# A change to a kernel

A Trainium2 kernel in Tile for eight cores. Each change is traced through the code before it is run; then its result is given, and at the end why.

## The inputs

From the reference program:

~~~python
D_MODEL = 1024
BATCH = 1
SEQ = 512
DEPTH = 1
HEAD_DIM = 64
D_MIX = D_MODEL
D_MOBA = D_MIX // 2
D_RET = D_MIX - D_MOBA
N_HEADS_MOBA = D_MOBA // HEAD_DIM
N_HEADS_RET = D_RET // HEAD_DIM
N_PROJ = 3 * D_MOBA + 4 * D_RET
MOBA_BLOCK = 256
MOBA_TOPK = 3
Q_BLOCK = 128
RET_CHUNK = 256
REL_BUCKETS = 32
REL_MAX_DIST = 128
ROPE_BASE = 10000.0
D_FF = ((8 * D_MODEL // 3 + 255) // 256) * 256
CONV_WIDTH = 3
EPS = 1e-6
NEG = -1e30
kernel_name = 'hybrid_moba_retention_block'
_drawn_inputs = setup_float32
def setup_float32(seed: int = 0) -> dict:
    key = jax.random.key(0)
    ks = jax.random.split(key, 12)
    L = DEPTH
    def nrm(k, shape, scale):
        return jax.random.normal(k, shape, jnp.float32) * scale
    return {
        'x': nrm(ks[0], (BATCH, SEQ, D_MODEL), 1.0),
        'norm_mix_pre': 1.0 + nrm(ks[1], (L, D_MODEL), 0.05),
        'w_in': nrm(ks[2], (L, D_MODEL, N_PROJ), D_MODEL ** -0.5),
        'rel_bias': nrm(ks[3], (REL_BUCKETS, N_HEADS_MOBA), 0.5),
        'w_out': nrm(ks[4], (L, D_MIX, D_MODEL), D_MIX ** -0.5),
        'norm_mix_post': 1.0 + nrm(ks[5], (L, D_MODEL), 0.05),
        'norm_ffn_pre': 1.0 + nrm(ks[6], (L, D_MODEL), 0.05),
        'w_up': nrm(ks[7], (L, D_MODEL, 2 * D_FF), D_MODEL ** -0.5),
        'conv_w': nrm(ks[8], (L, CONV_WIDTH, 2 * D_FF), CONV_WIDTH ** -0.5),
        'conv_b': nrm(ks[9], (L, 2 * D_FF), 0.02),
        'w_down': nrm(ks[10], (L, D_FF, D_MODEL), D_FF ** -0.5),
        'norm_ffn_post': 1.0 + nrm(ks[11], (L, D_MODEL), 0.05),
    }
def setup_float32(seed=0):
    import zlib
    import numpy as np
    out = dict(_drawn_inputs(seed))
    spreads = {}
    factors = {'conv_b': 3.396}
    for name, (base, spread) in spreads.items():
        noise = np.random.default_rng([zlib.crc32(name.encode()), seed]).standard_normal(out[name].shape)
        drawn = base * np.exp(spread * noise) if base else spread * noise
        out[name] = __import__('jax').numpy.asarray(drawn.astype(out[name].dtype))
    for name, factor in factors.items():
        out[name] = (out[name] * factor).astype(out[name].dtype)
    return out
def setup_inputs():
    return {k: jnp.asarray(v).astype(jnp.bfloat16) for k, v in setup_float32(0).items()}
~~~

## The kernel

This version passes the check below.

~~~python
import math
import ml_dtypes
import numpy as np
import concourse.bass as bass
from concourse import mybir
A = mybir.AluOpType
F = mybir.ActivationFunctionType
AX = mybir.AxisListType
BF = mybir.dt.bfloat16
F32 = mybir.dt.float32
E = mybir.EngineType
GROUPS = [list(range(8))]
EPS = 1e-6
MT = (128, 128, 96)
def input_shard_spec():
    return {"rel_bias": (None, ("core_a", "core_b", "hbm"))}
def _consts():
    bf = ml_dtypes.bfloat16
    n = np.arange(512)
    nf = np.maximum(n, 1).astype(np.float32)
    large = 16 + (np.log(nf / np.float32(16)) / np.float32(math.log(8.0)) * np.float32(16)).astype(np.int32)
    bucket = np.where(n < 16, n, np.minimum(large, 31))
    onehot = np.zeros((33, 640), np.float32)
    for u in range(640):
        onehot[bucket[511 - u] if u <= 511 else 32, u] = 1.0
    inv = np.float32(10000.0) ** (-np.arange(0, 64, 2, dtype=np.float32) / np.float32(64))
    ang = np.arange(512, dtype=np.float32)[None, :] * inv[:, None].astype(np.float32)
    cos, sin = np.cos(ang).astype(np.float64), np.sin(ang).astype(np.float64)
    tab = np.zeros((8, 128, 1024))
    for h in range(8):
        lg = math.log(1.0 - 2.0 ** (-5.0 - h))
        qd = np.exp((n - 256) * lg)[None, :]
        kd = np.exp((256 - n) * lg)[None, :] / 8
        tab[h, :, :512] = np.concatenate([cos * qd, cos * qd, cos * kd, cos * kd], 0)
        tab[h, :, 512:] = np.concatenate([sin * qd, sin * qd, sin * kd, sin * kd], 0)
    rot = np.zeros((128, 128), np.float32)
    for b in (0, 64):
        for m in range(32):
            rot[b + m + 32, b + m] = -1.0
            rot[b + m, b + m + 32] = 1.0
    ident = np.eye(128, dtype=np.float32)
    flip = ident[::-1].copy()
    p = np.arange(128)
    mask = (p[None, :] >= p[:, None]).astype(np.float32)
    quad = (p[:, None] % 32 == p[None, :] % 32).astype(np.float32)
    sel = (np.arange(4)[:, None] == p[None, :] // 32).astype(np.float32)
    mats = np.concatenate([ident, flip, rot, mask], 1)
    return mats.astype(bf), onehot.astype(bf), tab.astype(bf), quad, sel.astype(bf)
def kernel(tc, ins, outs):
    nc = tc.nc
    out = outs[0]
    x = ins["x"][0]
    w_in, w_out, w_up, w_down = ins["w_in"][0], ins["w_out"][0], ins["w_up"][0], ins["w_down"][0]
    mats_np, onehot_np, tab_np, quad_np, sel_np = _consts()
    mats_d = nc.inline_tensor(mats_np, name="mats")
    onehot_d = nc.inline_tensor(onehot_np, name="onehot")
    tab_d = nc.inline_tensor(tab_np, name="tabs")
    quad_d = nc.inline_tensor(quad_np, name="quadm")
    sel_d = nc.inline_tensor(sel_np, name="selm")
    r_dram = nc.dram_tensor("r_scratch", [640], BF)
    pid = nc.sync.partition_id()
    pidg = nc.gpsimd.partition_id()
    with tc.sbuf_pool(name="sb", bufs=1) as sb, tc.psum_pool(name="pt", bufs=2) as ppt, tc.psum_pool(name="pm", bufs=6) as ppm:
        def S(shape, dt, name):
            return sb.tile(shape, dt, name=name)
        def MM():
            return ppm.tile([128, 512], F32, name="mm")
        def TP():
            return ppt.tile([128, 1024], BF, name="tp")
        def load(eng, dst, s):
            eng.dma_start(out=dst, in_=s)
        bulk = []
        def bulk_load(dst, s):
            d = nc.sync.dma_start(out=dst, in_=s)
            if len(bulk) >= 3:
                tc.add_manual_dep(d.ins, bulk[-3].ins.name, mybir.DependencyInfo(mybir.DependencyClass.Sync, mybir.DependencyReason.SCHED_ONLY))
            bulk.append(d)
        start = tc.manual_schedule(engines={E.PE, E.Activation, E.DVE, E.SP, E.Pool})
        start.__enter__()
        mats = S([128, 512], BF, "mats")
        nc.scalar.dma_start(out=mats[:], in_=mats_d[:])
        oneh = S([33, 640], BF, "oneh")
        nc.scalar.dma_start(out=oneh[:], in_=onehot_d[:])
        nc.scalar.preload_act_table_set("natural_log_exp_and_others")
        ident, flip, rot, cmask = (mats[:, 128 * i:128 * i + 128] for i in range(4))
        wz = S([128, 512], BF, "wz")
        nc.vector.memset(wz[:], 0.0)
        rb = S([33, 1], BF, "rb")
        nc.vector.memset(rb[:], -1e30)
        eps = S([128, 1], F32, "eps")
        nc.vector.memset(eps[:], EPS)
        prow = S([8, 128], BF, "prow")
        xs = []
        for i in range(4):
            t = S([128, 1024], BF, f"xs{i}")
            load(nc.sync, t[:], x[i * 128:(i + 1) * 128, :])
            xs.append(t)
            if i == 0:
                load(nc.sync, prow[:], ins["norm_mix_pre"][0].rearrange("(k p) -> k p", p=128))
            if i == 1:
                load(nc.sync, rb[0:32, :], ins["rel_bias"][:, :])
        win = S([128, 8, 7, 64], BF, "win")
        wiv = w_in.rearrange("(k p) (g c) -> p k g c", p=128, c=512)
        for k in range(8):
            load(nc.sync, win[:, k], wiv[:, k, :, bass.ds(pid * 64, 64)])
        tab = S([128, 1024], BF, "tab")
        load(nc.sync, tab[:], tab_d[:][bass.ds(pid, 1)].rearrange("o p f -> (o p) f"))
        hb = S([128, 512], BF, "hb")
        base = r_dram[:]
        hb_src = bass.AP(base.tensor, base.offset, [[1, 128], [1, 512]])
        def rsqrt(dst, src, tmp):
            nc.scalar.activation(tmp, src, F.Ln, bias=eps[:])
            nc.scalar.activation(dst, tmp, F.Exp, scale=-0.5)
        def warm(n, ps=None):
            ps = MM() if ps is None else ps
            for _ in range(n):
                nc.tensor.matmul(ps[:], lhsT=wz[:, 0:128], rhs=wz[:], start=True, stop=True)
        warm(6)
        pc = TP()
        nc.tensor.transpose(pc[:, 0:8], prow[:], ident[0:8, 0:8])
        gcol = S([128, 16], F32, "gcol")
        nc.vector.tensor_copy(out=gcol[:, 0:8], in_=pc[:, 0:8])
        gb = S([128, 8, 128], BF, "gb")
        nc.gpsimd.tensor_copy(out=gb[:], in_=gcol[:, 0:8].unsqueeze(2).to_broadcast([128, 8, 128]))
        quad = S([128, 128], F32, "quad")
        load(nc.gpsimd, quad[:], quad_d[:])
        sel = S([4, 128], BF, "sel")
        load(nc.gpsimd, sel[:], sel_d[:])
        gp = S([4, 2, 256], BF, "gp")
        load(nc.gpsimd, gp[:, 0], ins["norm_mix_post"][0].rearrange("(q c) -> q c", q=4))
        load(nc.gpsimd, gp[:, 1], ins["norm_ffn_post"][0].rearrange("(q c) -> q c", q=4))
        xres = S([128, 2, 256], BF, "xres")
        xv = x.rearrange("(h s) (q c) -> q s h c", h=2, q=4)
        for q in range(4):
            load(nc.gpsimd, xres[32 * q:32 * q + 32], xv[q][bass.ds(pidg * 32, 32)])
        prow2 = S([8, 128], BF, "prow2")
        load(nc.gpsimd, prow2[:], ins["norm_ffn_pre"][0].rearrange("(k p) -> k p", p=128))
        cwrow = S([4, 2, 352], BF, "cwrow")
        cwv = ins["conv_w"][0].rearrange("j (g n) -> j g n", g=2)
        cbv = ins["conv_b"].rearrange("j (g n) -> j g n", g=2)
        load(nc.gpsimd, cwrow[0:3], cwv[:, :, bass.ds(pidg * 352, 352)])
        load(nc.gpsimd, cwrow[3:4], cbv[:, :, bass.ds(pidg * 352, 352)])
        hT0 = S([128, 8, 512], BF, "hT0")
        ssq = S([128, 4], F32, "ssq")
        lnv = S([128, 4], F32, "lnv")
        rstd = S([128, 4], F32, "rstd")
        junk = S([128, 1024], BF, "junk")
        def norm_x(h):
            for i in (2 * h, 2 * h + 1):
                nc.scalar.activation(junk[:], xs[i][:], F.Square, scale=1.0 / 32, accum_out=ssq[:, i:i + 1])
            rsqrt(rstd[:, 2 * h:2 * h + 2], ssq[:, 2 * h:2 * h + 2], lnv[:, 2 * h:2 * h + 2])
            for i in (2 * h, 2 * h + 1):
                nc.vector.tensor_scalar(out=xs[i][:], in0=xs[i][:], scalar1=rstd[:, i:i + 1], scalar2=None, op0=A.mult)
        def trans_x(*tiles):
            for i in tiles:
                tp = TP()
                for k in range(8):
                    nc.tensor.transpose(tp[:, k * 128:(k + 1) * 128], xs[i][:, k * 128:(k + 1) * 128], ident)
                nc.vector.tensor_tensor(out=hT0[:, :, i * 128:(i + 1) * 128], in0=tp[:].rearrange("p (k s) -> p k s", k=8), in1=gb[:], op=A.mult)
        Tp = [None, None]
        VG = [None, None]
        def proj(h, ks):
            if Tp[h] is None:
                Tp[h], VG[h] = MM(), MM()
            hs_ = slice(256 * h, 256 * h + 256)
            for k in ks:
                st, sp = k == 0, k == 7
                nc.tensor.matmul(Tp[h][:, 256:512], lhsT=win[:, k, 3:5, :], rhs=hT0[:, k, hs_], start=st, stop=sp, skip_group_check=True)
                nc.tensor.matmul(Tp[h][:, 0:256], lhsT=win[:, k, 0:2, :], rhs=hT0[:, k, hs_], start=False, stop=sp, skip_group_check=True)
                for ii in range(2):
                    i = 2 * h + ii
                    lh = hT0[:, k, i * 128:(i + 1) * 128]
                    nc.tensor.matmul(VG[h][:, ii * 192:ii * 192 + 64], lhsT=lh, rhs=win[:, k, 2, :], start=st and ii == 0, stop=sp, skip_group_check=True)
                    nc.tensor.matmul(VG[h][:, ii * 192 + 64:ii * 192 + 192], lhsT=lh, rhs=win[:, k, 5:7, :], start=False, stop=sp, skip_group_check=True)
        qm, km = S([128, 512], BF, "qm"), S([128, 512], BF, "km")
        qr, kr = S([128, 512], BF, "qr"), S([128, 512], BF, "kr")
        for w in (qm, km, qr, kr):
            nc.gpsimd.memset(w[64:128, :], 0.0)
        vv = S([128, 4, 128], BF, "vv")
        mx, sm, ri = S([128, 4], F32, "mx"), S([128, 4], F32, "sm"), S([128, 4], F32, "ri")
        mv = S([128, 4], F32, "mv")
        lny, ry = S([128, 4], F32, "lny"), S([128, 4], F32, "ry")
        sil = S([128, 4, 64], F32, "sil")
        yn = S([128, 4, 64], BF, "yn")
        yR = [S([128, 8, 32], BF, f"yR{h}") for h in range(2)]
        a_mark = {}
        def scores(sp, c0, i, start):
            n = 128 * (i + 1)
            nc.tensor.matmul(sp[:, c0:c0 + n], lhsT=flip, rhs=hb[:, 512 - n:512], start=start, stop=False, skip_group_check=True)
            nc.tensor.matmul(sp[:, c0:c0 + n], lhsT=qm[:, i * 128:(i + 1) * 128], rhs=km[:, 0:n], start=False, stop=True, skip_group_check=True)
            return sp[:, c0:c0 + n]
        def transP(i, P, eng):
            n = 128 * (i + 1)
            tp = TP()
            for j in range(i + 1):
                a_mark[f"PT{i // 2}"] = nc.tensor.transpose(tp[:, j * 128:(j + 1) * 128], P[:, j * 128:(j + 1) * 128], ident)
            PT = S([128, n], BF, f"PT{i}")
            if eng == "a":
                nc.scalar.activation(PT[:], tp[:, 0:n], F.Copy)
            else:
                nc.vector.tensor_copy(out=PT[:], in_=tp[:, 0:n])
            return PT
        def attention(h):
            hs_ = slice(256 * h, 256 * h + 256)
            i0, i2 = 2 * h, slice(2 * h, 2 * h + 2)
            T, V = Tp[h], VG[h]
            V3 = V[:, 0:384].rearrange("p (i c) -> p i c", i=2)
            raw = S([128, 256], BF, f"raw{h}")
            nc.scalar.activation(raw[:], T[:, 256:512], F.Copy)
            nc.scalar.activation(qm[0:64, hs_], T[0:64, 0:256], F.Copy, scale=0.125)
            yield "raw"
            gc, e = S([128, 2, 64], F32, f"gc{h}"), S([128, 2, 64], F32, f"ge{h}")
            nc.vector.tensor_scalar(out=gc[:], in0=V3[:, :, 128:192], scalar1=-80.0, scalar2=None, op0=A.max)
            nc.scalar.activation(e[:], gc[:], F.Exp, scale=-1.0)
            nc.scalar.activation(e[:], e[:], F.Ln, bias=1.0)
            nc.scalar.activation(e[:], e[:], F.Exp, scale=-1.0)
            nc.gpsimd.tensor_tensor(out=sil[:, i2], in0=gc[:], in1=e[:], op=A.mult)
            yield "gate"
            m1, m2 = S([128, 256], BF, f"m1{h}"), S([128, 256], BF, f"m2{h}")
            nc.vector.tensor_tensor(out=m1[:], in0=raw[:], in1=tab[:, 256 * h:256 * h + 256], op=A.mult)
            sw = MM()
            nc.tensor.matmul(sw[:, 0:256], lhsT=rot, rhs=raw[:], start=True, stop=True)
            nc.vector.tensor_tensor(out=m2[:], in0=sw[:, 0:256], in1=tab[:, 512 + 256 * h:768 + 256 * h], op=A.mult)
            nc.vector.tensor_tensor(out=qr[0:64, hs_], in0=m1[0:64], in1=m2[0:64], op=A.add)
            nc.vector.tensor_tensor(out=kr[0:64, hs_], in0=m1[64:128], in1=m2[64:128], op=A.add)
            vs = S([128, 2], F32, f"vs{h}")
            nc.vector.tensor_reduce(out=vs[:], in_=V3[:, :, 64:128], axis=AX.X, op=A.add)
            nc.vector.tensor_copy(out=vv[:, i2, 0:64], in_=V3[:, :, 0:64])
            nc.vector.scalar_tensor_tensor(out=vv[:, i2, 64:128], in0=vs[:].unsqueeze(2).to_broadcast([128, 2, 64]), scalar=-1.0 / 64, in1=V3[:, :, 64:128], op0=A.mult, op1=A.add)
            nc.vector.tensor_copy(out=km[0:64, hs_], in_=T[64:128, 0:256])
            yield "rot"
            at = S([128, 4, 256], BF, f"at{h}")
            aps = [MM() for _ in range(h + 1)]
            for j in list(range(2 * h, 2 * h + 2)) + list(range(2 * h)):
                off = 128 if j == 2 * h + 1 else 0
                c0 = 256 * (j % 2) + off
                nc.tensor.matmul(aps[j // 2][:, c0:256 * (j % 2) + 256], lhsT=kr[:, j * 128:(j + 1) * 128], rhs=qr[:, 256 * h + off:256 * h + 256], start=j % 2 == 0, stop=True, skip_group_check=True)
            j = 2 * h
            nc.vector.tensor_tensor(out=at[:, j, 0:128], in0=aps[h][:, 0:128], in1=cmask, op=A.mult)
            nc.vector.tensor_tensor(out=at[:, j + 1, 128:256], in0=aps[h][:, 384:512], in1=cmask, op=A.mult)
            nc.scalar.activation(at[:, j, 128:256], aps[h][:, 128:256], F.Copy)
            if h:
                nc.scalar.activation(at[:, 0:2, :], aps[0][:].rearrange("p (j c) -> p j c", j=2), F.Copy)
            yield "A"
            s0t = MM()
            s0 = scores(s0t, 0, i0, True)
            s1 = scores(s0t, 128, i0 + 1, False) if h == 0 else scores(MM(), 0, i0 + 1, True)
            yield "S"
            nc.vector.tensor_reduce(out=mx[:, i0:i0 + 1], in_=s0, axis=AX.X, op=A.max, negate=True)
            nc.vector.tensor_reduce(out=mx[:, i0 + 1:i0 + 2], in_=s1, axis=AX.X, op=A.max, negate=True)
            yield "max"
            P0 = S([128, 128 * (i0 + 1)], BF, f"P{i0}")
            nc.scalar.activation(P0[:], s0, F.Exp, bias=mx[:, i0:i0 + 1], accum_out=sm[:, i0:i0 + 1])
            yield "P0"
            YO = MM()
            Yv = YO[:, 0:128].rearrange("p (i c) -> p i c", i=2)
            Ov = s0t[:, 384:512].rearrange("p (i c) -> p i c", i=2)
            for ii in range(2):
                i = 2 * h + ii
                for j in range(i + 1):
                    nc.tensor.matmul(Yv[:, ii], lhsT=at[:, j, ii * 128:ii * 128 + 128], rhs=vv[:, j, 64:128], start=ii == 0 and j == 0, stop=j == i, skip_group_check=True)
            for ii in range(2):
                nc.scalar.activation(yn[:, i0 + ii], Yv[:, ii], F.Square, scale=0.125, accum_out=mv[:, i0 + ii:i0 + ii + 1])
            yield "Y"
            P1 = S([128, 128 * (i0 + 2)], BF, f"P{i0 + 1}")
            nc.scalar.activation(P1[:], s1, F.Exp, bias=mx[:, i0 + 1:i0 + 2], accum_out=sm[:, i0 + 1:i0 + 2])
            yield "P1"
            rsqrt(ry[:, i2], mv[:, i2], lny[:, i2])
            yield "ry"
            PT0 = transP(i0, P0, "v")
            yield "T0"
            PT1 = transP(i0 + 1, P1, "v")
            yield "T1"
            ycat = S([128, 2, 128], BF, f"ycat{h}")
            for ii in range(2):
                nc.vector.scalar_tensor_tensor(out=ycat[:, ii, 64:128], in0=Yv[:, ii], scalar=ry[:, i0 + ii:i0 + ii + 1], in1=sil[:, i0 + ii], op0=A.mult, op1=A.mult)
            yield "yr"
            for ii, PT in ((0, PT0), (1, PT1)):
                i = 2 * h + ii
                for j in range(i + 1):
                    nc.tensor.matmul(Ov[:, ii], lhsT=PT[:, j * 128:(j + 1) * 128], rhs=vv[:, j, 0:64], start=ii == 0 and j == 0, stop=j == i, skip_group_check=True)
            nc.vector.reciprocal(out=ri[:, i2], in_=sm[:, i2])
            nc.vector.tensor_tensor(out=ycat[:, :, 0:64], in0=Ov, in1=ri[:, i2].unsqueeze(2).to_broadcast([128, 2, 64]), op=A.mult)
            yield "PV"
            yT = S([128, 8, 32], BF, f"yT{h}")
            tp = TP()
            for ii in range(2):
                nc.tensor.transpose(tp[:, ii * 128:(ii + 1) * 128], ycat[:, ii, :], ident)
            nc.vector.tensor_copy(out=yT[:].rearrange("p a b -> p (a b)"), in_=tp[:, 0:256])
            a2a(yR[h][:], yT[:])
            yield "send"
        n_coll = [0]
        def stream():
            n_coll[0] += 1
            return f"s{n_coll[0]}"
        def a2a(dst, src):
            with tc.collective(replica_groups=GROUPS, stream=stream(), shared_outs=[dst], sems=1) as cc:
                (r,) = cc.sems
                inc = cc.remote_dma_broadcast_einops(dst, src, remote_sem=r, rearrange="R p S f -> S p R f")
                cc.wait_inc(r, inc, acquire=[dst])
        def gather(dst, src):
            with tc.collective(replica_groups=GROUPS, stream=stream(), shared_outs=[dst], sems=1) as cc:
                (r,) = cc.sems
                inc = cc.remote_dma_broadcast_einops(dst, src, remote_sem=r, repeat="R p f -> S p R f")
                cc.wait_inc(r, inc, acquire=[dst])
        cw = S([128, 6, 4], F32, "cw")
        gpb = S([128, 2, 256], BF, "gpb")
        halo = S([128, 6, 2], F32, "halo")
        def params():
            pc2 = TP()
            nc.tensor.transpose(pc2[:, 32:40], prow2[:], ident[0:8, 0:8])
            nc.vector.tensor_copy(out=gcol[:, 8:16], in_=pc2[:, 32:40])
            for g in range(2):
                for t in range(3):
                    nc.tensor.transpose(pc2[0:MT[t], (g * 3 + t) * 4:(g * 3 + t) * 4 + 4], cwrow[:, g, 128 * t:128 * t + MT[t]], ident[0:4, 0:4])
            for g in range(2):
                nc.vector.tensor_copy(out=cw[:, g * 3:g * 3 + 2, :], in_=pc2[:, g * 12:g * 12 + 8].rearrange("p (t j) -> p t j", j=4))
                nc.vector.tensor_copy(out=cw[0:96, g * 3 + 2, :], in_=pc2[0:96, g * 12 + 8:g * 12 + 12])
            gpp = MM()
            nc.tensor.matmul(gpp[:], lhsT=sel[:], rhs=gp[:].rearrange("q a c -> q (a c)"), start=True, stop=True)
            nc.scalar.activation(gpb[:], gpp[:].rearrange("p (a c) -> p a c", a=2), F.Copy)
            nc.vector.memset(halo[:], 0.0)
        x2 = [S([128, 256], F32, f"x2{h}") for h in range(2)]
        hT = [S([128, 8, 256], BF, f"hT{h}") for h in range(2)]
        def sq(src, name):
            q = S([128, 1], F32, name + "q")
            j = S([128, 256], BF, name + "j")
            nc.scalar.activation(j[:], src, F.Square, scale=1.0 / 32, accum_out=q[:])
            return q
        def tot(q):
            pp = MM()
            nc.tensor.matmul(pp[:, 0:1], lhsT=quad[:], rhs=q[:], start=True, stop=True, skip_group_check=True)
            return pp
        def rs(pp, name):
            ln, r = S([128, 1], F32, name + "l"), S([128, 1], F32, name + "r")
            rsqrt(r[:], pp[:, 0:1], ln[:])
            return r
        def wout(h):
            z = MM()
            for k in range(8):
                for q in range(4):
                    nc.tensor.matmul(z[32 * q:32 * q + 32, 0:256], lhsT=yR[h][:, k, :], rhs=wo[:, k, 256 * q:256 * q + 256], start=k == 0, stop=k == 7, tile_position=(0, 32 * q))
            yield "z"
            zt = S([128, 256], F32, f"zt{h}")
            q1 = sq(z[:, 0:256], f"n1{h}")
            nc.vector.tensor_tensor(out=zt[:], in0=z[:, 0:256], in1=gpb[:, 0], op=A.mult)
            yield "n1s"
            p1 = tot(q1)
            yield "n1p"
            r1 = rs(p1, f"n1{h}")
            nc.vector.scalar_tensor_tensor(out=x2[h][:], in0=zt[:], scalar=r1[:], in1=xres[:, h], op0=A.mult, op1=A.add)
            yield "n1"
            q2 = sq(x2[h][:], f"n2{h}")
            yield "n2s"
            p2 = tot(q2)
            yield "n2p"
            r2 = rs(p2, f"n2{h}")
            hn = S([128, 256], BF, f"hn{h}")
            nc.vector.tensor_scalar(out=hn[:], in0=x2[h][:], scalar1=r2[:], scalar2=None, op0=A.mult)
            yield "n2"
            tp = TP()
            for c in range(2):
                nc.tensor.transpose(tp[:, c * 128:(c + 1) * 128], hn[:, c * 128:(c + 1) * 128], ident)
            hs = S([128, 8, 32], BF, f"hs{h}")
            nc.vector.tensor_tensor(
                out=hs[:].rearrange("p (q c) r -> p c q r", c=2),
                in0=tp[:, 0:256].rearrange("p (c q r) -> p c q r", c=2, q=4),
                in1=gcol[:, 8:16].rearrange("p (q c) -> p c q", c=2).unsqueeze(3).to_broadcast([128, 2, 4, 32]), op=A.mult)
            gather(hT[h][:], hs[:].rearrange("p k r -> p (k r)"))
            yield "hs"
        fs = [[None] * 3, [None] * 3]
        cv = {}
        def up(h, t, g):
            M = MT[t]
            ps = MM()
            hv = hT[h][:].rearrange("p R (k r) -> p R k r", k=8)
            for k in range(8):
                nc.tensor.matmul(ps[0:M, 2:258].rearrange("p (R r) -> p R r", R=8), lhsT=wup[:, k, g, 128 * t:128 * t + M], rhs=hv[:, :, k, :], start=k == 0, stop=k == 7)
            gi = g * 3 + t
            c = cw[0:M, gi, :]
            u = S([128, 256], F32, f"u{h}{t}{g}")
            nc.scalar.activation(ps[0:M, 0:2], halo[0:M, gi], F.Copy)
            nc.scalar.activation(u[0:M, :], ps[0:M, 2:258], F.Identity, bias=c[:, 3:4], scale=c[:, 2:3])
            if h == 0:
                nc.scalar.activation(halo[0:M, gi], ps[0:M, 256:258], F.Copy)
            nc.vector.scalar_tensor_tensor(out=u[0:M, :], in0=ps[0:M, 1:257], scalar=c[:, 1:2], in1=u[0:M, :], op0=A.mult, op1=A.add)
            uo = u if g == 0 else S([128, 256], BF, f"ub{h}{t}")
            nc.vector.scalar_tensor_tensor(out=uo[0:M, :], in0=ps[0:M, 0:256], scalar=c[:, 0:1], in1=u[0:M, :], op0=A.mult, op1=A.add)
            cv[h, t, g] = uo
        fT = {(h, t): S([128, 256], BF, f"f{h}{t}") for h in range(2) for t in range(3)}
        for h in range(2):
            nc.gpsimd.memset(fT[h, 2][MT[2]:128, :], 0.0)
        def act(h, t):
            M = MT[t]
            ga = S([128, 256], BF, f"ga{h}{t}")
            nc.scalar.activation(ga[0:M, :], cv[h, t, 0][0:M, :], F.Gelu_apprx_tanh)
            f = fT[h, t]
            nc.vector.tensor_tensor(out=f[0:M, :], in0=ga[0:M, :], in1=cv[h, t, 1][0:M, :], op=A.mult)
            fR = S([128, 8, 32], BF, f"fR{h}{t}")
            a2a(fR[:], f[:].rearrange("p (R r) -> p R r", R=8))
            fs[h][t] = fR
        def down(h, t, y2):
            for R in range(8):
                for q in range(4):
                    nc.tensor.matmul(y2[32 * q:32 * q + 32, 0:256], lhsT=fs[h][t][0:MT[t], R, :], rhs=wd[t][0:MT[t], R, 256 * q:256 * q + 256], start=t == 0 and R == 0, stop=t == 2 and R == 7, tile_position=(0, 32 * q))
        oR = [S([128, 8, 256], BF, f"oR{h}") for h in range(2)]
        f0o = [None, None]
        def finish(h, y2):
            q3 = sq(y2[:, 0:256], f"n3{h}")
            yt = S([128, 256], F32, f"yt{h}")
            nc.vector.tensor_tensor(out=yt[:], in0=y2[:, 0:256], in1=gpb[:, 1], op=A.mult)
            yield "s"
            r3 = rs(tot(q3), f"n3{h}")
            o = S([128, 256], BF, f"o{h}")
            nc.vector.scalar_tensor_tensor(out=o[:], in0=yt[:], scalar=r3[:], in1=x2[h][:], op0=A.mult, op1=A.add)
            f0o[h] = o
            yield "o"
        def store(h):
            ov = out[0].rearrange("(h R r) (q c) -> h q r R c", h=2, R=8, q=4)
            for q in range(4):
                eng = nc.sync if h == 0 or q % 2 == 0 else nc.scalar
                eng.dma_start(out=ov[h, q], in_=oR[h][32 * q:32 * q + 32])
        norm_x(0)
        warm(5)
        trans_x(0, 1)
        norm_x(1)
        rrow = S([1, 640], BF, "rrow")
        for c in range(2):
            rp = MM()
            nc.tensor.matmul(rp[0:1, 0:320], lhsT=rb[:], rhs=oneh[:, c * 320:(c + 1) * 320], start=True, stop=True)
            nc.scalar.activation(rrow[:, c * 320:(c + 1) * 320], rp[0:1, 0:320], F.Copy)
        nc.scalar.dma_start(out=r_dram[:].rearrange("(o n) -> o n", o=1), in_=rrow[:])
        nc.sync.dma_start(out=hb[:], in_=hb_src)
        wo = S([128, 8, 1024], BF, "wo")
        wov = w_out.rearrange("(h r p) d -> h p r d", p=64, h=2)
        for c in range(4):
            for h in range(2):
                load(nc.sync, wo[64 * h:64 * h + 64, 2 * c:2 * c + 2], wov[h][:, 2 * c:2 * c + 2])
        wup = S([128, 8, 2, 352], BF, "wup")
        wuv = w_up.rearrange("(k p) (g n) -> p k g n", p=128, g=2)
        for kk in range(4):
            for g in range(2):
                bulk_load(wup[:, 2 * kk:2 * kk + 2, g], wuv[:, 2 * kk:2 * kk + 2, g, bass.ds(pid * 352, 352)])
        wd = []
        for t in range(3):
            w = S([128, 8, 1024], BF, f"wd{t}")
            for R in range(8):
                bulk_load(w[0:MT[t], R], w_down[352 * R + 128 * t:352 * R + 128 * t + MT[t], :])
            wd.append(w)
        proj(0, range(0, 4))
        trans_x(2, 3)
        proj(0, range(4, 8))
        Tp[1], VG[1] = MM(), MM()
        start.__exit__(None, None, None)
        end = tc.manual_schedule(engines={E.PE, E.Activation, E.DVE, E.SP})
        end.__enter__()
        a0, a1 = attention(0), attention(1)
        w0, w1 = wout(0), wout(1)
        def go(g, *names):
            for n in names:
                got = next(g)
                assert got == n, (got, n)
        go(a0, "raw", "gate", "rot")
        proj(1, range(0, 3))
        go(a0, "A", "S", "max", "P0", "Y")
        proj(1, range(3, 5))
        go(a0, "P1", "ry", "T0")
        proj(1, range(5, 6))
        go(a0, "T1")
        proj(1, range(6, 7))
        go(a0, "yr", "PV")
        proj(1, range(7, 8))
        go(a0, "send")
        wt = MM()
        go(a1, "raw", "gate")
        warm(2, wt)
        params()
        go(a1, "rot")
        warm(2, wt)
        go(w0, "z")
        go(a1, "A", "S")
        go(w0, "n1s", "n1p")
        warm(3, wt)
        go(a1, "max")
        go(w0, "n1")
        go(a1, "P0")
        go(w0, "n2s", "n2p")
        go(a1, "Y")
        warm(2, wt)
        go(w0, "n2")
        go(a1, "P1")
        go(w0, "hs")
        go(a1, "ry", "T0", "T1", "yr")
        warm(2, wt)
        go(a1, "PV", "send")
        warm(6, wt)
        up(0, 0, 0)
        go(w1, "z", "n1s")
        up(0, 0, 1)
        go(w1, "n1p", "n1", "n2s")
        up(0, 1, 0)
        go(w1, "n2p", "n2")
        up(0, 1, 1)
        go(w1, "hs")
        nc.scalar.preload_act_table_set("gelu_apprx_tanh_and_others")
        act(0, 0)
        act(0, 1)
        for h, t in ((0, 2), (1, 0), (1, 1), (1, 2)):
            up(h, t, 0)
            up(h, t, 1)
            act(h, t)
        nc.scalar.preload_act_table_set("natural_log_exp_and_others")
        y0, y1 = MM(), MM()
        for t in range(3):
            down(0, t, y0)
        f0, f1 = finish(0, y0), finish(1, y1)
        go(f0, "s")
        down(1, 0, y1)
        go(f0, "o")
        gather(oR[0][:], f0o[0][:])
        store(0)
        down(1, 1, y1)
        down(1, 2, y1)
        go(f1, "s", "o")
        gather(oR[1][:], f0o[1][:])
        store(1)
        end.__exit__(None, None, None)
~~~

## The check

Each version is built for the chip and then run in the instruction-level simulator with its race detector on. The run must end, and the outputs must be finite and agree with the reference within bounds. A version can fail by a data race, a semaphore race, a deadlock, NaN or inf, wrong values, a read of memory that it has not written, or a refusal by the build. The simulator fills memory that was never written with NaN and refuses most reads of bytes that still belong to an earlier tile. Tile gives a tile its slot at its first write; tiles of one tag take their slots in the order in which the code first writes them, while other ready work may be reordered; a deadlock over slots is found when the kernel is built.

## Change 1, to the kernel above

~~~diff
--- before.py
+++ after.py
@@ -31,8 +31,11 @@
         lg = math.log(1.0 - 2.0 ** (-5.0 - h))
         qd = np.exp((n - 256) * lg)[None, :]
         kd = np.exp((256 - n) * lg)[None, :] / 8
-        tab[h, :, :512] = np.concatenate([cos * qd, cos * qd, cos * kd, cos * kd], 0)
-        tab[h, :, 512:] = np.concatenate([sin * qd, sin * qd, sin * kd, sin * kd], 0)
+        tc_ = np.concatenate([cos * qd, cos * qd, cos * kd, cos * kd], 0)
+        ts_ = np.concatenate([sin * qd, sin * qd, sin * kd, sin * kd], 0)
+        for b in range(2):
+            tab[h, :, 512 * b:512 * b + 256] = tc_[:, 256 * b:256 * b + 256]
+            tab[h, :, 512 * b + 256:512 * b + 512] = ts_[:, 256 * b:256 * b + 256]
     rot = np.zeros((128, 128), np.float32)
     for b in (0, 64):
         for m in range(32):
@@ -78,33 +81,32 @@
         start = tc.manual_schedule(engines={E.PE, E.Activation, E.DVE, E.SP, E.Pool})
         start.__enter__()
         mats = S([128, 512], BF, "mats")
-        nc.scalar.dma_start(out=mats[:], in_=mats_d[:])
         oneh = S([33, 640], BF, "oneh")
-        nc.scalar.dma_start(out=oneh[:], in_=onehot_d[:])
+        xs = [S([128, 1024], BF, f"xs{i}") for i in range(4)]
+        prow = S([8, 128], BF, "prow")
+        rb = S([33, 1], BF, "rb")
+        nc.scalar.dma_start(out=xs[1][:], in_=x[128:256, :])
         nc.scalar.preload_act_table_set("natural_log_exp_and_others")
         ident, flip, rot, cmask = (mats[:, 128 * i:128 * i + 128] for i in range(4))
         wz = S([128, 512], BF, "wz")
         nc.vector.memset(wz[:], 0.0)
-        rb = S([33, 1], BF, "rb")
         nc.vector.memset(rb[:], -1e30)
         eps = S([128, 1], F32, "eps")
         nc.vector.memset(eps[:], EPS)
-        prow = S([8, 128], BF, "prow")
-        xs = []
-        for i in range(4):
-            t = S([128, 1024], BF, f"xs{i}")
-            load(nc.sync, t[:], x[i * 128:(i + 1) * 128, :])
-            xs.append(t)
-            if i == 0:
-                load(nc.sync, prow[:], ins["norm_mix_pre"][0].rearrange("(k p) -> k p", p=128))
-            if i == 1:
-                load(nc.sync, rb[0:32, :], ins["rel_bias"][:, :])
+        load(nc.sync, xs[0][:], x[0:128, :])
+        load(nc.sync, mats[:], mats_d[:])
+        load(nc.gpsimd, prow[:], ins["norm_mix_pre"][0].rearrange("(k p) -> k p", p=128))
+        load(nc.gpsimd, rb[0:32, :], ins["rel_bias"][:, :])
+        load(nc.gpsimd, oneh[:], onehot_d[:])
         win = S([128, 8, 7, 64], BF, "win")
         wiv = w_in.rearrange("(k p) (g c) -> p k g c", p=128, c=512)
         for k in range(8):
             load(nc.sync, win[:, k], wiv[:, k, :, bass.ds(pid * 64, 64)])
-        tab = S([128, 1024], BF, "tab")
-        load(nc.sync, tab[:], tab_d[:][bass.ds(pid, 1)].rearrange("o p f -> (o p) f"))
+        tab = S([128, 2, 512], BF, "tab")
+        tabv = tab_d[:][bass.ds(pid, 1)].rearrange("o p (h f) -> (o p) h f", h=2)
+        load(nc.sync, tab[:, 0], tabv[:, 0])
+        for i in (2, 3):
+            load(nc.sync, xs[i][:], x[i * 128:(i + 1) * 128, :])
         hb = S([128, 512], BF, "hb")
         base = r_dram[:]
         hb_src = bass.AP(base.tensor, base.offset, [[1, 128], [1, 512]])
@@ -145,12 +147,12 @@
         lnv = S([128, 4], F32, "lnv")
         rstd = S([128, 4], F32, "rstd")
         junk = S([128, 1024], BF, "junk")
-        def norm_x(h):
-            for i in (2 * h, 2 * h + 1):
-                nc.scalar.activation(junk[:], xs[i][:], F.Square, scale=1.0 / 32, accum_out=ssq[:, i:i + 1])
+        def sqx(i):
+            nc.scalar.activation(junk[:], xs[i][:], F.Square, scale=1.0 / 32, accum_out=ssq[:, i:i + 1])
+        def rsx(h):
             rsqrt(rstd[:, 2 * h:2 * h + 2], ssq[:, 2 * h:2 * h + 2], lnv[:, 2 * h:2 * h + 2])
-            for i in (2 * h, 2 * h + 1):
-                nc.vector.tensor_scalar(out=xs[i][:], in0=xs[i][:], scalar1=rstd[:, i:i + 1], scalar2=None, op0=A.mult)
+        def scx(i):
+            nc.vector.tensor_scalar(out=xs[i][:], in0=xs[i][:], scalar1=rstd[:, i:i + 1], scalar2=None, op0=A.mult)
         def trans_x(*tiles):
             for i in tiles:
                 tp = TP()
@@ -217,10 +219,10 @@
             nc.gpsimd.tensor_tensor(out=sil[:, i2], in0=gc[:], in1=e[:], op=A.mult)
             yield "gate"
             m1, m2 = S([128, 256], BF, f"m1{h}"), S([128, 256], BF, f"m2{h}")
-            nc.vector.tensor_tensor(out=m1[:], in0=raw[:], in1=tab[:, 256 * h:256 * h + 256], op=A.mult)
+            nc.vector.tensor_tensor(out=m1[:], in0=raw[:], in1=tab[:, h, 0:256], op=A.mult)
             sw = MM()
             nc.tensor.matmul(sw[:, 0:256], lhsT=rot, rhs=raw[:], start=True, stop=True)
-            nc.vector.tensor_tensor(out=m2[:], in0=sw[:, 0:256], in1=tab[:, 512 + 256 * h:768 + 256 * h], op=A.mult)
+            nc.vector.tensor_tensor(out=m2[:], in0=sw[:, 0:256], in1=tab[:, h, 256:512], op=A.mult)
             nc.vector.tensor_tensor(out=qr[0:64, hs_], in0=m1[0:64], in1=m2[0:64], op=A.add)
             nc.vector.tensor_tensor(out=kr[0:64, hs_], in0=m1[64:128], in1=m2[64:128], op=A.add)
             vs = S([128, 2], F32, f"vs{h}")
@@ -420,17 +422,21 @@
             for q in range(4):
                 eng = nc.sync if h == 0 or q % 2 == 0 else nc.scalar
                 eng.dma_start(out=ov[h, q], in_=oR[h][32 * q:32 * q + 32])
-        norm_x(0)
-        warm(5)
-        trans_x(0, 1)
-        norm_x(1)
         rrow = S([1, 640], BF, "rrow")
         for c in range(2):
             rp = MM()
             nc.tensor.matmul(rp[0:1, 0:320], lhsT=rb[:], rhs=oneh[:, c * 320:(c + 1) * 320], start=True, stop=True)
-            nc.scalar.activation(rrow[:, c * 320:(c + 1) * 320], rp[0:1, 0:320], F.Copy)
+            nc.vector.tensor_copy(out=rrow[:, c * 320:(c + 1) * 320], in_=rp[0:1, 0:320])
+        sqx(0)
+        sqx(1)
+        rsx(0)
+        scx(0)
+        scx(1)
         nc.scalar.dma_start(out=r_dram[:].rearrange("(o n) -> o n", o=1), in_=rrow[:])
+        warm(4)
+        trans_x(0, 1)
         nc.sync.dma_start(out=hb[:], in_=hb_src)
+        load(nc.sync, tab[:, 1], tabv[:, 1])
         wo = S([128, 8, 1024], BF, "wo")
         wov = w_out.rearrange("(h r p) d -> h p r d", p=64, h=2)
         for c in range(4):
@@ -447,9 +453,7 @@
             for R in range(8):
                 bulk_load(w[0:MT[t], R], w_down[352 * R + 128 * t:352 * R + 128 * t + MT[t], :])
             wd.append(w)
-        proj(0, range(0, 4))
-        trans_x(2, 3)
-        proj(0, range(4, 8))
+        proj(0, range(0, 8))
         Tp[1], VG[1] = MM(), MM()
         start.__exit__(None, None, None)
         end = tc.manual_schedule(engines={E.PE, E.Activation, E.DVE, E.SP})
@@ -461,39 +465,40 @@
                 got = next(g)
                 assert got == n, (got, n)
         go(a0, "raw", "gate", "rot")
-        proj(1, range(0, 3))
-        go(a0, "A", "S", "max", "P0", "Y")
-        proj(1, range(3, 5))
-        go(a0, "P1", "ry", "T0")
-        proj(1, range(5, 6))
-        go(a0, "T1")
-        proj(1, range(6, 7))
-        go(a0, "yr", "PV")
-        proj(1, range(7, 8))
+        sqx(2)
+        go(a0, "A")
+        sqx(3)
+        go(a0, "S", "max")
+        rsx(1)
+        go(a0, "P0")
+        scx(2)
+        scx(3)
+        go(a0, "Y", "P1", "ry", "T0")
+        trans_x(2)
+        go(a0, "T1", "yr")
+        trans_x(3)
+        go(a0, "PV")
+        proj(1, range(0, 2))
         go(a0, "send")
+        proj(1, range(2, 8))
         wt = MM()
         go(a1, "raw", "gate")
+        params()
+        go(w0, "z", "n1s")
+        go(a1, "rot")
+        go(w0, "n1p", "n1")
         warm(2, wt)
-        params()
-        go(a1, "rot")
+        go(a1, "A")
+        go(w0, "n2s", "n2p")
+        go(a1, "S")
+        go(w0, "n2")
+        go(a1, "max", "P0")
         warm(2, wt)
-        go(w0, "z")
-        go(a1, "A", "S")
-        go(w0, "n1s", "n1p")
-        warm(3, wt)
-        go(a1, "max")
-        go(w0, "n1")
-        go(a1, "P0")
-        go(w0, "n2s", "n2p")
-        go(a1, "Y")
-        warm(2, wt)
-        go(w0, "n2")
-        go(a1, "P1")
         go(w0, "hs")
-        go(a1, "ry", "T0", "T1", "yr")
+        go(a1, "Y", "P1", "ry", "T0", "T1", "yr")
         warm(2, wt)
         go(a1, "PV", "send")
-        warm(6, wt)
+        warm(2, wt)
         up(0, 0, 0)
         go(w1, "z", "n1s")
         up(0, 0, 1)
~~~

### Trace

1. The diff, hunk by hunk.
 - `_consts`: `tab` columns are regrouped per half `b` into 256 of cos, then 256 of sin.
 - Opening loads: `xs[1]` moves to the ACT queue, `mats` to SP, and `prow`, `rb`, `oneh` to Pool. `tab` becomes [128, 2, 512] in two loads, and xs2/xs3 load after `win`.
 - `norm_x` splits into `sqx`, `rsx`, `scx`, on the same `junk`, `ssq`, `lnv`, `rstd`.
 - `attention`: `tab` indices change.
 - Prologue: `rrow` is evacuated by DVE, norms reordered, `warm(4)`, `tab[:, 1]` loaded after `hb`. `proj(0)` runs whole; xs2/xs3 work leaves the prologue.
 - Epilogue order: `sqx/rsx/scx/trans_x` for 2 and 3 are woven into a0, `proj(1)` comes after PV, `params` and w0 come earlier, and warm counts change. Tags `mm` (6 slots) and `tp` (2).

2. Table values. For b=0, DRAM columns 0:256 are cos of positions 0..255 and 256:512 are sin. For b=1, 512:768 are cos of 256..511 and 768:1024 are sin. `rearrange("o p (h f) -> (o p) h f", h=2)` gives f=512, so `tab[:, h, 0:256]` is cos and `tab[:, h, 256:512]` is sin of half h. Each is [128, 256], like `raw`. The loop variable `b` does not disturb `h`, and `tc_` does not hide `tc`.

3. Who writes `tab` before it is read? Half 0 is loaded on SP before xs2; half 1 after `hb`. `m1` for h=0 reads half 0; for h=1, half 1. Both loads precede their readers in the code, so Tile inserts the waits. Indexing `tabv[:, 0]` after a dynamic slice adds only a static offset to the AP.

4. `rb`: `memset(rb[:], -1e30)` on DVE precedes `load(nc.gpsimd, rb[0:32, :], ...)`, so the load waits for the memset and row 32 keeps -1e30. The matmul reads `rb` and `oneh` after their Pool loads. These are plain non-casting, non-transposing bf16 copies, and the Trainium skill's DMA page lists plain transfers issued from GpSimd as SWDGE, so the queue change is legal. `prow` and `mats` are both written before `nc.tensor.transpose(pc...)`.

5. `nc.vector.tensor_copy(out=rrow..., in_=rp[0:1, 0:320])` reads fp32 PSUM and writes bf16 SBUF; the Trainium skill's PSUM page lets VectorE read PSUM, and the 4-byte rule binds only writes into PSUM. Is the store ordered behind it? `nc.scalar.dma_start(out=r_dram...)` reads `rrow`, now written by DVE, so it gets a cross-engine wait. `hb` is issued later on SP and reads `r_dram`; the DRAM dependency stands in code order (store, warm, trans_x, hb).

6. Could the prologue queues lock? SP: xs0, mats, win, tab half 0, xs2, xs3, then hb. hb waits on ACT's store. ACT: xs1 load, table load, sqx(0), sqx(1), rsx(0), store; it needs xs0 and xs1 and the DVE copies. DVE: memsets, gcol copy, rrow copies, scx(0), scx(1). The rrow copies need PE, whose order is warm(6), the pc transpose, the rp matmuls. Those need only Pool loads and `mats`. Pool needs the rb memset, then gcol for `gb`. Every edge points to earlier work, so there is no cycle.

7. Norm splitting. `sqx(0)`, `sqx(1)` fill ssq columns 0 and 1, then `rsx(0)` reads 0:2 and `scx` scales. Later `sqx(2)`, `sqx(3)` fill columns 2 and 3, `rsx(1)` reads 2:4, and `scx(2)`, `scx(3)` scale. Then `trans_x(2)`, `trans_x(3)` write hT0 columns 256:512. `proj(0)` uses only 0:256; `proj(1)` uses 256:512 and starts after both. No unwritten read.

8. Does attention 0 need half 1? For i=0,1, `km[:, 0:n]` has n up to 256; `at` uses j=0,1; `vv[:, j]` uses j up to 1; `hb[:, 512-n:512]` is fully loaded. No half-1 value is touched.

9. Interleaving a0. ACT: A copies, sqx(3), rsx(1), P0. DVE: max, scx(2), scx(3), PT0 copy, hT0 for tile 2, PT1 copy, yr, hT0 for tile 3. PE: S, Y, T0, trans_x(2), T1, trans_x(3), PV. rsx(1) needs xs2/xs3, whose loads stand before hb on SP; scx needs rsx(1), already issued on ACT ahead of P0. P0 needs `mx`, before scx on DVE. No engine waits for something behind it.

10. `tp` slots: T0, trans 2, T1, trans 3, send. The third needs PT0's copy, the fourth needs trans 2's multiply, the fifth PT1's copy; each reader stands ahead on DVE. `pc2` follows send in the same manner.

11. `mm` slots, by first write: warm, rp, rp, warm, Tp0, VG0, sw, aps, s0t, YO, Tp1, VG1, gpp, z, sw1, p1, wt, aps1, aps0, p2, s0t1, s1, YO1. At Tp1 and VG1 the live ones are s0t and YO; Tp0 and VG0 were last read in "rot". At sw1: Tp1, VG1, gpp and z at most, with s0t and YO read earlier on DVE. The tight place is S of a1: wt, aps1, aps0, p2, s0t1, s1 make six. YO1 then needs one freed: aps readers are ACT and DVE instructions from "A", which wait only on earlier PE work. p2's reader in "n2" precedes P0 on ACT. So YO1 obtains a slot.

12. wt is now first written after p1, not before params. Slots go by first write, and its last use is `warm(2, wt)` before `up(0, 0, 0)`. Each warm matmul has `start=True` and nobody reads the result.

13. Accumulation. `proj(1, range(0, 2))` then `range(2, 8)`: k=0 alone starts, k=7 alone stops. The first matmul clears the bank's bits, and the 0:256 group then overwrites cleared columns, as the Trainium skill's PSUM page describes. The "send" transposes go to a `tp` bank.

14. Generator names. a0: raw, gate, rot, A, S, max, P0, Y, P1, ry, T0, T1, yr, PV, send. a1 the same. w0: z, n1s, n1p, n1, n2s, n2p, n2, hs. No assertion trips. `gpb` and gcol 8:16 come from `params()`, which precedes "n1s" and "hs".

15. Collectives: could z before a1's "rot" hang the cores? z waits for yR[0], sent by each core in a0 "send", which precedes every wait on it. The order remains a2a 0, gather 0, a2a 1 on all cores.

16. Weighing: no fault met. The riskiest new access is the sixth-slot crowding at a1's S and Y, closed by the aps readers being issued in "A". The forecast is a pass, with slight doubt over the dynamic `tabv` slicing and Pool queue ordering around collectives.

Verdict before the run: it passes the check (chance of passing: 85 in 100).

### Result

The version passed the check.

## Why change 1 passed

A near version read memory that it had not written, or went out of bounds:

~~~text
concourse.bass_interp.WorkerFailure: Worker process crashed during simulation: 1 (exit code 1), 3 (exit code 1), 4 (exit code 1), 5 (exit code 1), 6 (exit code 1), 7 (exit code 1), 8 (exit code 1)
Worker 1 raised RuntimeError: Attempt to read data for sbuf tensor gpb_198 (id: 48) accessed memory that's uninitialized
(The other workers' errors are in this exception's `raised`, and on stderr.)
~~~

From that version to this one:

~~~diff
--- before.py
+++ after.py
@@ -484,9 +484,9 @@
         wt = MM()
         go(a1, "raw", "gate")
+        params()
         go(w0, "z", "n1s")
         go(a1, "rot")
         go(w0, "n1p", "n1")
         warm(2, wt)
-        params()
         go(a1, "A")
         go(w0, "n2s", "n2p")
~~~

The easiest place to break was the new position of `params()`. It is the only writer of `gpb`: `nc.scalar.activation(gpb[:], gpp[:]...)`. The first reader is `wout(0)`, in the piece that ends with "n1s": `in1=gpb[:, 0]`. The change moves "z" and "n1s" of `w0` up to just after a1's "raw", "gate", so the write has to stand ahead of "n1s". Here `params()` stands directly before `go(w0, "z", "n1s")`, and the multiply depends on that write.

The near version had `params()` after `warm(2, wt)`, behind "n1s", and its run stopped with "sbuf tensor gpb_198 (id: 48) accessed memory that's uninitialized". The message names the tile but not the reader; by the code it is the "n1s" multiply, the only `gpb` read ahead of `params()`. The two versions differ only in that one move. The rule comes from the check: memory must be written before it is read. The dependencies that Tile itself adds here tie a read only to a write that the code has already made.

The other results of `params()` are read later: `gcol[:, 8:16]` in "hs", `cw` and `halo` in `up`. The half-1 work keeps its order too, with `sqx`, `rsx(1)`, `scx` and `trans_x` all ahead of `proj(1, range(0, 2))`. What a chip would do was not run.

The trace in hindsight. The forecast was right. Step 14 decided it: "`gpb` and gcol 8:16 come from `params()`, which precedes "n1s" and "hs"". Step 16 ranked slot crowding as the riskiest place, while the near run broke at `gpb`.

Two steps are false in an "only", harmlessly. Step 6: "Those need only Pool loads and `mats`"; `warm(6)` reads `wz`, and row 32 of `rb` comes from `memset`, both DVE writes that stand ahead of the `rrow` copies. Step 11: "which wait only on earlier PE work"; the two `cmask` multiplies also read the `mats` load, which ended long before.

The pass settles, for the build and the simulator, the doubts about `tabv` slicing, the Pool queue and the six `mm` slots.

To carry over. When a helper generator's step is moved earlier in a hand-written schedule, list the tiles that step reads and check that the call writing each one, here `params()` for `gpb`, still stands before it.
